# A change to a kernel

A Trainium2 kernel in Tile. Each change is traced through the code before it is run; then its result is given, and at the end why.

## The inputs

From the reference program:

~~~python
D_MODEL = 1024
BATCH = 1
SEQ = 1024
DEPTH = 1
MIX_WIDTH = D_MODEL
DIFF_WIDTH = MIX_WIDTH // 2
RET_WIDTH = MIX_WIDTH - DIFF_WIDTH
N_DIFF_HEADS = 4
DIFF_HEAD_DIM = DIFF_WIDTH // N_DIFF_HEADS // 2
DIFF_V_DIM = 2 * DIFF_HEAD_DIM
N_RET_HEADS = 4
RET_HEAD_DIM = RET_WIDTH // N_RET_HEADS
D_FF = 4 * D_MODEL
Q_BLOCK = 128
RET_CHUNK = 128
NORM_EPS = 1e-5
IN_WIDTH = 3 * DIFF_WIDTH + 4 * RET_WIDTH
kernel_name = "hybrid_diffattn_retention_block"
_first_inputs = setup_inputs
_narrow_inputs = setup_inputs
_drawn_inputs = setup_inputs
def setup_inputs(seed: int = 0) -> dict:
    key = jax.random.key(seed)
    ks = jax.random.split(key, 16)
    f32 = jnp.float32
    def nrm(k, shape, scale):
        return jax.random.normal(k, shape, f32) * scale
    return {
        "x": nrm(ks[0], (BATCH, SEQ, D_MODEL), 1.0),
        "norm1_g": 1.0 + nrm(ks[1], (DEPTH, D_MODEL), 0.02),
        "w_in": nrm(ks[2], (DEPTH, D_MODEL, IN_WIDTH), D_MODEL ** -0.5),
        "lambda_q1": nrm(ks[3], (DEPTH, DIFF_HEAD_DIM), 0.1),
        "lambda_k1": nrm(ks[4], (DEPTH, DIFF_HEAD_DIM), 0.1),
        "lambda_q2": nrm(ks[5], (DEPTH, DIFF_HEAD_DIM), 0.1),
        "lambda_k2": nrm(ks[6], (DEPTH, DIFF_HEAD_DIM), 0.1),
        "diff_norm_g": 1.0 + nrm(ks[7], (DEPTH, DIFF_V_DIM), 0.02),
        "ret_norm_g": 1.0 + nrm(ks[8], (DEPTH, RET_WIDTH), 0.02),
        "w_out": nrm(ks[9], (DEPTH, MIX_WIDTH, D_MODEL), MIX_WIDTH ** -0.5),
        "norm2_g": 1.0 + nrm(ks[10], (DEPTH, D_MODEL), 0.02),
        "w_up": nrm(ks[11], (DEPTH, D_MODEL, D_FF), D_MODEL ** -0.5),
        "w_down": nrm(ks[12], (DEPTH, D_FF, D_MODEL), D_FF ** -0.5),
        "final_norm_g": 1.0 + nrm(ks[13], (D_MODEL,), 0.02),
    }
def setup_inputs(seed=0):
    import zlib
    import numpy as np
    out = dict(_first_inputs(seed))
    spreads = {}
    factors = {'lambda_q1': 4.024,
     'lambda_k1': 2.917,
     'lambda_q2': 8.0,
     'diff_norm_g': 5.299,
     'ret_norm_g': 7.959,
     'norm2_g': 3.582,
     'final_norm_g': 2.733}
    for name, (base, spread) in spreads.items():
        noise = np.random.default_rng([zlib.crc32(name.encode()), seed]).standard_normal(out[name].shape)
        drawn = base * np.exp(spread * noise) if base else spread * noise
        out[name] = __import__('jax').numpy.asarray(drawn.astype(out[name].dtype))
    for name, factor in factors.items():
        out[name] = (out[name] * factor).astype(out[name].dtype)
    return out
def setup_inputs(seed=0):
    out = dict(_narrow_inputs(seed))
    wider = {'lambda_q2': 12.0, 'diff_norm_g': 3.99, 'ret_norm_g': 4.05, 'final_norm_g': 3.07}
    for name, times in wider.items():
        mean = out[name].mean()
        out[name] = (mean + times * (out[name] - mean)).astype(out[name].dtype)
    return out
def setup_inputs(seed=0):
    import zlib
    import numpy as np
    out = dict(_drawn_inputs(seed))
    spreads = {}
    factors = {'lambda_q2': 8.0}
    for name, (base, spread) in spreads.items():
        noise = np.random.default_rng([zlib.crc32(name.encode()), seed]).standard_normal(out[name].shape)
        drawn = base * np.exp(spread * noise) if base else spread * noise
        out[name] = __import__('jax').numpy.asarray(drawn.astype(out[name].dtype))
    for name, factor in factors.items():
        out[name] = (out[name] * factor).astype(out[name].dtype)
    return out
~~~

## The kernel

This version passes the check below.

~~~python
import math
from contextlib import ExitStack
import numpy as np
import concourse.bass as bass
import concourse.tile as tile
from concourse import mybir
from concourse._compat import with_exitstack
F32 = mybir.dt.float32
F32R = mybir.dt.float32r
AF = mybir.ActivationFunctionType
ALU = mybir.AluOpType
P = 128
S = 1024
D = 1024
NB = S // P
KC = D // P
DFF = 4096
NFU = DFF // P
NH = 4
EPS = 1e-5
LAMBDA_INIT = 0.8 - 0.6 * math.exp(-0.3 * 0)
MASKED = -1.0e30
WARM = 10
SLOTS = {"x": 16, "raw": 5, "pair": 12, "m": 5, "p": 4, "tab": 2}
@with_exitstack
def hybrid_block_kernel(
    ctx: ExitStack,
    tc: tile.TileContext,
    xT: bass.AP,
    x: bass.AP,
    w_in: bass.AP,
    w_out: bass.AP,
    w_up: bass.AP,
    w_down: bass.AP,
    gains: bass.AP,
    gf: bass.AP,
    lam_vecs: bass.AP,
    consts: bass.AP,
    decay: bass.AP,
    out: bass.AP,
):
    nc = tc.nc
    PSUM = bass.MemoryType.PSUM
    const = ctx.enter_context(tc.tile_pool(name="const", bufs=1))
    small = ctx.enter_context(tc.tile_pool(name="small", bufs=3))
    wst = ctx.enter_context(tc.tile_pool(name="wst", bufs=1))
    big = ctx.enter_context(tc.tile_pool(name="big", bufs=1))
    psU = ctx.enter_context(tc.tile_pool(name="psU", bufs=2, space=PSUM))
    psS = ctx.enter_context(tc.tile_pool(name="psS", bufs=2, space=PSUM))
    psT = ctx.enter_context(tc.tile_pool(name="psT", bufs=2, space=PSUM))
    def f(t):
        return t.bitcast(F32)
    def slot(tag, name, shape=(P, 1024), dt=F32):
        return big.tile(list(shape), dt, tag=tag, name=name, bufs=SLOTS[tag])
    def tiny(name, n=1):
        return small.tile([P, n], F32, name=name, tag=f"t{n}", bufs=12 if n < 4 else 6)
    def bank(name):
        return psU.tile([P, 512], F32, tag="u", name=name)
    def banks(name):
        return psS.tile([P, S], F32, tag="s", name=name)
    def tbank(name):
        return psT.tile([P, 512], F32, tag="t", name=name)
    def half(i):
        return slice(i * 512, i * 512 + 512)
    def blk(i):
        return slice(i * P, i * P + P)
    def split(hi, lo, src, lo_eng=None):
        nc.scalar.activation(hi, src, AF.Copy)
        (lo_eng or nc.vector).tensor_tensor(lo, src, f(hi), op=ALU.subtract)
    def weight_tiles(name, pool=None):
        raw = wst.tile([P, 1024], F32, tag="wraw", name=f"{name}_raw", bufs=2)
        if pool is None:
            hi = wst.tile([P, 1024], F32R, tag="whi", name=f"{name}_hi", bufs=2)
            lo = wst.tile([P, 1024], F32R, tag="wlo", name=f"{name}_lo", bufs=2)
        else:
            hi, lo = (slot(pool[i], f"{name}_{i}", dt=F32R) for i in range(2))
        return raw, hi, lo
    def weight(src, name, pool=None):
        raw, hi, lo = weight_tiles(name, pool)
        dst = raw if len(src.shape) == 2 else raw.rearrange("p (a b) -> p a b", a=src.shape[1])
        nc.sync.dma_start(dst, src)
        split(hi, lo, raw, nc.gpsimd)
        return hi, lo
    def rsqrt_mean(dst, ssum, n, tmp):
        nc.vector.tensor_scalar(tmp, ssum, 1.0 / n, EPS, op0=ALU.mult, op1=ALU.add)
        nc.gpsimd.tensor_tensor(dst, tmp, nhalf[:, : dst.shape[-1]], op=ALU.pow)
    gains_sb = const.tile([P, 24], F32, name="gains_sb")
    nc.sync.dma_start(gains_sb, gains)
    g1 = gains_sb[:, 0:8]
    dng = const.tile([P, 1], F32, name="dng")
    nc.vector.tensor_scalar(dng, gains_sb[:, 8:9], 1.0 - LAMBDA_INIT, None, op0=ALU.mult)
    rng = gains_sb[:, 9:13]
    g2c = gains_sb[:, 13:21]
    ident = const.tile([P, P], F32, name="ident")
    maskM = const.tile([P, P], F32, name="maskM")
    ones = const.tile([P, P], F32, name="ones")
    nc.gpsimd.memset(ones, 1.0)
    nhalf = const.tile([P, NB], F32, name="nhalf")
    nc.gpsimd.memset(nhalf, -0.5)
    warm = tbank("warm")
    for i in range(WARM):
        nc.tensor.matmul(warm[:, blk(0)], ones, ones, start=True, stop=True)
    xg_hi = [slot("x", f"xg_hi{c}", dt=F32R) for c in range(KC)]
    xg_lo = [slot("x", f"xg_lo{c}", dt=F32R) for c in range(KC)]
    x_raw = [slot("pair", f"xTraw{c}") for c in range(KC)]
    w_units = {u: weight_tiles(f"w_in{u}") for u in (0, 4)}
    def load_x(c, lo_=0, n=S):
        cs = slice(lo_, lo_ + n)
        raw, hi, lo = x_raw[c][:, cs], xg_hi[c][:, cs], xg_lo[c][:, cs]
        nc.sync.dma_start(raw, xT[blk(c), cs])
        nc.scalar.activation(hi, raw, AF.Copy, scale=g1[:, c : c + 1])
        nc.vector.scalar_tensor_tensor(
            lo, raw, g1[:, c : c + 1], f(hi), op0=ALU.mult, op1=ALU.subtract
        )
    def load_w(u, i):
        ws_ = slice(i * 256, i * 256 + 256)
        raw, hi, lo = (t[:, ws_] for t in w_units[u])
        nc.sync.dma_start(raw, w_in[u, :, ws_])
        split(hi, lo, raw, nc.gpsimd)
    load_w(0, 0)
    load_x(0, 0, 512)
    load_w(4, 0)
    load_x(0, 512, 512)
    load_x(1)
    for i in range(1, 4):
        load_w(0, i)
        load_w(4, i)
        load_x(2 * i)
        load_x(2 * i + 1)
    w_units = {u: w_units[u][1:] for u in w_units}
    nc.sync.dma_start(ident, consts[:, 1152:1280])
    ss1 = const.tile([P, NB], F32, name="ss1")
    rstd1 = const.tile([P, NB], F32, name="rstd1")
    rstdB = slot("tab", "rstdB")
    for hf in range(2):
        for b in range(hf * 4, hf * 4 + 4):
            xb = slot("pair", f"xb{b}")
            nc.sync.dma_start(xb, x[blk(b), :])
            nc.scalar.activation(xb, xb, AF.Square, accum_out=ss1[:, b : b + 1])
        if hf == 0:
            w_units[8] = weight(w_in[8], "w_in8", ("p", "p"))
        ts = slice(hf * 4, hf * 4 + 4)
        rsqrt_mean(rstd1[:, ts], ss1[:, ts], D, tiny("ms", 4))
        diag = slot("pair", f"diag{hf}", (P, 4, P))
        for i in range(4):
            b = hf * 4 + i
            nc.vector.tensor_scalar(diag[:, i, :], ident, rstd1[:, b : b + 1], None, op0=ALU.mult)
        pb = tbank(f"rstdB_ps{hf}")
        nc.tensor.matmul(pb, ones, diag.rearrange("p a b -> p (a b)"), start=True, stop=True)
        nc.scalar.activation(rstdB[:, half(hf)], pb, AF.Copy)
    tabD = slot("tab", "tabD")
    nc.sync.dma_start(tabD, consts[:, 0:1024])
    nc.sync.dma_start(maskM, consts[:, 1024:1152])
    lv = slot("p", "lv", (P, 4, 64))
    nc.sync.dma_start(lv, lam_vecs.partition_broadcast(P))
    ld = const.tile([P, 2], F32, name="ld")
    lj = slot("p", "lj", (P, 64))
    for i in range(2):
        nc.vector.tensor_tensor_reduce(
            lj, lv[:, 2 * i, :], lv[:, 2 * i + 1, :], 1.0, 0.0, ALU.mult, ALU.add, ld[:, i : i + 1]
        )
    le = const.tile([P, 2], F32, name="le")
    nc.scalar.activation(le, ld, AF.Exp)
    neglam = const.tile([P, 1], F32, name="neglam")
    nc.vector.tensor_tensor(neglam, le[:, 1:2], le[:, 0:1], op=ALU.subtract)
    nc.vector.tensor_scalar(neglam, neglam, -LAMBDA_INIT, None, op0=ALU.add)
    def proj_matmuls(ps, w, hf, c):
        whi, wlo = w
        for a, r, first, last in (
            (whi, xg_hi, c == 0, False),
            (whi, xg_lo, False, False),
            (wlo, xg_hi, False, c == KC - 1),
        ):
            nc.tensor.matmul(ps, a[:, blk(c)], r[c][:, half(hf)], start=first, stop=last)
    def evacuate(dst, ps, tab, scale):
        if scale is None:
            nc.vector.tensor_tensor(dst, ps, tab, op=ALU.mult)
        else:
            nc.vector.scalar_tensor_tensor(dst, ps, scale, tab, op0=ALU.mult, op1=ALU.mult)
    def unit(u, dst, key, row=None, scale=None):
        w = weight(w_in[u], f"w_in{u}")
        t = slot("raw", f"proj{u}")
        tab = rstdB
        if row is not None:
            tab = t
            nc.sync.dma_start(t, decay[row : row + 1, :].partition_broadcast(P))
            nc.vector.tensor_tensor(t, t, rstdB, op=ALU.mult)
        for hf in range(2):
            ps = bank(f"pj{u}_{hf}")
            for c in range(KC):
                proj_matmuls(ps, w, hf, c)
                if c % 2 and c < KC - 1:
                    yield
            evacuate(t[:, half(hf)], ps, tab[:, half(hf)], scale)
            if hf == 1:
                dst[key] = t
            yield
    def q_scale(h):
        return 2.0 ** (8.0 * (h + 1) / NH) / 8.0
    raws = [dict() for _ in range(2 * NH)]
    def projections():
        for h in range(1, NH):
            yield from unit(h, raws[h], "q", scale=q_scale(h))
            yield from unit(4 + h, raws[h], "k")
            yield from unit(8 + h, raws[h], "v")
        for h in range(NH):
            d = raws[NH + h]
            yield from unit(16 + h, d, "k", row=4 + h)
            yield from unit(12 + h, d, "q", row=h)
            yield from unit(20 + h, d, "v")
            yield from unit(24 + h, d, "g")
    def pair(src, name):
        hi, lo = slot("pair", f"{name}_hi", dt=F32R), slot("pair", f"{name}_lo", dt=F32R)
        split(hi, lo, src)
        return hi, lo
    def to_tokens(src, hi_of, lo_of, name):
        for g in range(2):
            pt = tbank(f"{name}_tr{g}")
            for i in range(4):
                nc.tensor.transpose(pt[:, blk(i)], src[:, blk(g * 4 + i)], ident)
            p4 = pt.rearrange("p (a b) -> p a b", a=4)
            nc.scalar.activation(hi_of(g), p4, AF.Copy)
            nc.vector.tensor_tensor(lo_of(g), p4, f(hi_of(g)), op=ALU.subtract)
    def values(src, name):
        vs = [slot("pair", f"{name}_{g}", (P, 4, 2, P), F32R) for g in range(2)]
        to_tokens(src, lambda g: vs[g][:, :, 0, :], lambda g: vs[g][:, :, 1, :], name)
        return lambda j: vs[j // 4][:, j % 4, :, :].rearrange("p a b -> p (a b)")
    def attention(h, mix):
        slope = 2.0 ** (-8.0 * (h + 1) / NH)
        d = raws[h]
        lower, upper = slice(0, 64), slice(64, 128)
        qt, kt = d.pop("q"), d.pop("k")
        qs = [slot("pair", f"q{h}_{m}", dt=F32R) for m in range(2)]
        ks = [slot("pair", f"k{h}_{m}", dt=F32R) for m in range(2)]
        klo = slot("pair", f"klo{h}", dt=F32R)
        for m, (own, other) in enumerate(((lower, upper), (upper, lower))):
            nc.scalar.activation(qs[m][own, :], qt[own, :], AF.Copy)
            nc.vector.tensor_tensor(
                qs[m][other, :], qt[own, :], f(qs[m][own, :]), op=ALU.subtract
            )
            nc.scalar.activation(ks[m][own, :], kt[own, :], AF.Copy)
            nc.vector.tensor_copy(ks[m][other, :], f(ks[m][own, :]))
            nc.vector.tensor_tensor(klo[own, :], kt[own, :], f(ks[m][own, :]), op=ALU.subtract)
        v = values(d.pop("v"), f"v{h}")
        o = slot("m", f"ao{h}", (P, NB, P))
        ss = tiny("ass", NB)
        rstd = tiny("arstd", NB)
        def scores(t):
            L = (t + 1) * P
            mx, sm = tiny("mx", 2), tiny("sm", 2)
            pm = []
            pss = [banks(f"sc{h}_{t}_{m}") for m in range(2)]
            for lo_ in range(0, L, 512):
                hs = slice(lo_, min(L, lo_ + 512))
                for m in range(2):
                    nc.tensor.matmul(
                        pss[m][:, hs], qs[m][:, blk(t)], ks[m][:, hs], start=True, stop=False
                    )
                for m, ms in enumerate((lower, upper)):
                    nc.tensor.matmul(
                        pss[m][:, hs], qs[m][ms, blk(t)], klo[ms, hs], start=False, stop=True
                    )
            for m in range(2):
                ps = pss[m]
                sb = slot("p", f"p{h}_{t}_{m}")
                nc.vector.tensor_tensor_reduce(
                    sb[:, :L], ps[:, :L], tabD[:, S - L : S], 1.0, -3.0e38,
                    ALU.add, ALU.max, mx[:, m : m + 1],
                )
                nm = tiny("nm")
                nc.vector.tensor_scalar(nm, mx[:, m : m + 1], -slope, None, op0=ALU.mult)
                nc.scalar.activation(
                    sb[:, :L], sb[:, :L], AF.Exp, bias=nm, scale=slope, accum_out=sm[:, m : m + 1]
                )
                pm.append(sb)
            rs = tiny("rs", 2)
            nc.vector.reciprocal(rs, sm)
            cc = tiny("cc")
            nc.vector.tensor_scalar(
                cc, rs[:, 1:2], sm[:, 0:1], neglam, op0=ALU.mult, op1=ALU.mult
            )
            nc.vector.scalar_tensor_tensor(
                pm[0][:, :L], pm[1][:, :L], cc, pm[0][:, :L], op0=ALU.mult, op1=ALU.add
            )
            return pm[0], rs
        def to_keys(t, A):
            parts = []
            for g0 in range(0, t + 1, 4):
                n = min(4, t + 1 - g0)
                pt = tbank(f"at{h}_{t}_{g0}")
                for i in range(n):
                    nc.tensor.transpose(pt[:, blk(i)], A[:, blk(g0 + i)], ident)
                a2 = slot("pair", f"a{h}_{t}_{g0}", (P, 2, 512), F32R)
                ahi, alo = a2[:, 0, : n * P], a2[:, 1, : n * P]
                nc.scalar.activation(ahi, pt[:, : n * P], AF.Copy)
                nc.vector.tensor_tensor(alo, pt[:, : n * P], f(ahi), op=ALU.subtract)
                parts += [(ahi[:, blk(i)], alo[:, blk(i)]) for i in range(n)]
            return parts
        def weighted(t, parts, rs):
            po = tbank(f"av{h}_{t}")
            for j, (ahi, alo) in enumerate(parts):
                nc.tensor.matmul(po[:, :256], ahi, v(j), start=(j == 0), stop=False)
                nc.tensor.matmul(po[:, :256], alo, v(j), start=False, stop=(j == t))
            o1 = small.tile([P, P], F32, name="o1", tag="o", bufs=2)
            nc.scalar.activation(o1, po[:, P:256], AF.Copy, scale=rs[:, 0:1])
            nc.vector.scalar_tensor_tensor(
                o[:, t, :], po[:, 0:P], rs[:, 0:1], o1, op0=ALU.mult, op1=ALU.add
            )
            oj = small.tile([P, P], F32, name="oj", tag="oj", bufs=1)
            nc.scalar.activation(oj, o[:, t, :], AF.Square, accum_out=ss[:, t : t + 1])
        def finish(g):
            gs = slice(g * 4, g * 4 + 4)
            rsqrt_mean(rstd[:, gs], ss[:, gs], P, tiny("ams", 4))
            pt = tbank(f"amt{h}_{g}")
            for i in range(4):
                t = g * 4 + i
                nc.scalar.activation(o[:, t, :], o[:, t, :], AF.Copy, scale=rstd[:, t : t + 1])
                nc.tensor.transpose(pt[:, blk(i)], o[:, t, :], ident)
            nc.scalar.activation(mix[:, half(g)], pt, AF.Copy, scale=dng)
        yield 3
        ahead = scores(0)
        yield 2
        for n in range(len(late)):
            late.pop(0)()
        for t in range(NB):
            A, rs = ahead
            if t + 1 < NB:
                ahead = scores(t + 1)
            parts = to_keys(t, A)
            yield 1.4
            weighted(t, parts, rs)
            if t == 5:
                finish(0)
            yield 1.2
        late.append(lambda: finish(1))
    def retention(h, mix):
        d = raws[NH + h]
        kt = d.pop("k")
        khi, klo = pair(kt, f"k_r{h}")
        qt = d.pop("q")
        qs = [slot("pair", f"q_r{h}_{g}", (P, 4, 2, P), F32R) for g in range(2)]
        for g in range(2):
            q4 = qt[:, half(g)].rearrange("p (a b) -> p a b", a=4)
            split(qs[g][:, :, 0, :], qs[g][:, :, 1, :], q4)
        kd = [slot("pair", f"kd{h}_{i}", (P, NB, P), F32R) for i in range(2)]
        to_tokens(
            kt,
            lambda g: kd[0][:, g * 4 : g * 4 + 4, :],
            lambda g: kd[1][:, g * 4 : g * 4 + 4, :],
            f"kd{h}",
        )
        yield 1.5
        v = values(d.pop("v"), f"v_r{h}")
        yield 2
        gt = d.pop("g")
        sg = slot("tab", f"sg{h}")
        nc.scalar.activation(sg, gt, AF.Sigmoid)
        nc.vector.tensor_tensor(gt, gt, sg, op=ALU.mult)
        o = slot("m", f"ro{h}", (P, NB, P))
        ss = tiny("rss", NB)
        rstd = tiny("rrstd", NB)
        pst = banks(f"state{h}")
        def steps():
            st = None
            step = 0
            for g in range(2):
                ps = banks(f"rs{h}_{g}")
                for i in range(4):
                    c = g * 4 + i
                    q2 = qs[g][:, i, :, :].rearrange("p a b -> p (a b)")
                    o2 = i * 256
                    nc.tensor.matmul(
                        ps[:, o2 : o2 + 256], khi[:, blk(c)], q2, start=(i % 2 == 0), stop=False,
                        skip_group_check=True,
                    )
                    nc.tensor.matmul(
                        ps[:, o2 : o2 + P], klo[:, blk(c)], q2[:, :P], start=False, stop=True,
                        skip_group_check=True,
                    )
                p4 = ps.rearrange("p (a t b) -> p a t b", a=4, t=2)
                w = slot("tab", f"rw{h}_{g}", (P, 4, P))
                nc.scalar.activation(w, p4[:, :, 1, :], AF.Copy)
                nc.vector.tensor_tensor(w, p4[:, :, 0, :], w, op=ALU.add)
                nc.vector.tensor_tensor(
                    w, w, maskM.unsqueeze(1).to_broadcast([P, 4, P]), op=ALU.mult
                )
                a2 = slot("pair", f"ra{h}_{g}", (P, 2, 512), F32R)
                ahi, alo = a2[:, 0, :], a2[:, 1, :]
                split(ahi, alo, w.rearrange("p a b -> p (a b)"))
                yield step
                step += 1
                for i in range(4):
                    c = g * 4 + i
                    po = tbank(f"rp{h}_{c}")[:, :256]
                    if c:
                        for a in range(2):
                            nc.tensor.matmul(po, qs[g][:, i, a, :], st, start=(a == 0), stop=False)
                    nc.tensor.matmul(po, ahi[:, blk(i)], v(c), start=(c == 0), stop=False)
                    nc.tensor.matmul(po, alo[:, blk(i)], v(c), start=False, stop=True)
                    if c < NB - 1:
                        for a in range(2):
                            nc.tensor.matmul(
                                pst[:, :256], kd[a][:, c, :], v(c),
                                start=(c == 0 and a == 0), stop=(a == 1), skip_group_check=True,
                            )
                        s1 = small.tile([P, P], F32, name="s1", tag="s1", bufs=1)
                        nc.scalar.activation(s1, pst[:, P:256], AF.Copy)
                        nc.vector.tensor_tensor(s1, pst[:, :P], s1, op=ALU.add)
                        st = small.tile([P, 256], F32R, name="st", bufs=2, tag="st")
                        split(st[:, :P], st[:, P:], s1)
                    o1 = small.tile([P, P], F32, name="o1", tag="o", bufs=2)
                    nc.scalar.activation(o1, po[:, P:256], AF.Copy)
                    nc.vector.tensor_tensor(o[:, c, :], po[:, 0:P], o1, op=ALU.add)
                    oj = small.tile([P, P], F32, name="oj", tag="oj", bufs=1)
                    nc.scalar.activation(oj, o[:, c, :], AF.Square, accum_out=ss[:, c : c + 1])
                    yield step
                    step += 1
        def finish(g):
            gs = slice(g * 4, g * 4 + 4)
            rsqrt_mean(rstd[:, gs], ss[:, gs], P, tiny("rms", 4))
            pt2 = tbank(f"rmt{h}_{g}")
            for i in range(4):
                c = g * 4 + i
                nc.scalar.activation(o[:, c, :], o[:, c, :], AF.Copy, scale=rstd[:, c : c + 1])
                nc.tensor.transpose(pt2[:, blk(i)], o[:, c, :], ident)
            nc.vector.scalar_tensor_tensor(
                mix[:, half(g)], pt2, rng[:, h : h + 1], gt[:, half(g)], op0=ALU.mult, op1=ALU.mult
            )
        for step in steps():
            yield 3 if step in (0, 5) else 2.25
            if step == 0:
                for n in range(len(late)):
                    late.pop(0)()
            if step == 6:
                finish(0)
        if h < NH - 1:
            late.append(lambda: finish(1))
        else:
            finish(1)
    mixes = {}
    mix_parts = {}
    x1 = {}
    def out_pass(th, ch):
        two = banks(f"op{th}{ch}")
        ps = [two[:, half(0)], two[:, half(1)], bank(f"op{th}{ch}_2"), bank(f"op{th}{ch}_3")]
        for hd in range(2 * NH):
            if hd % 2 == 0:
                src = w_out[hd * P : hd * P + 256, half(ch)].rearrange("(i p) c -> p i c", p=P)
                whi, wlo = weight(src, f"w_out{th}{ch}{hd}")
            if ch == 0:
                m2 = slot("x", f"mx{hd}_{th}", (P, 2, 512), F32R)
                split(m2[:, 0, :], m2[:, 1, :], mixes[hd][:, half(th)])
                mix_parts[hd, th] = (m2[:, 0, :], m2[:, 1, :])
            mhi, mlo = mix_parts[hd, th]
            ws_ = half(hd % 2)
            for b in range(4):
                for m, r, first, last in (
                    (mhi, whi, hd == 0, False),
                    (mlo, whi, False, False),
                    (mhi, wlo, False, hd == 2 * NH - 1),
                ):
                    nc.tensor.matmul(ps[b], m[:, blk(b)], r[:, ws_], start=first, stop=last)
            yield
        for b in range(4):
            xb = x1[th * 4 + b][:, half(ch)]
            nc.vector.tensor_tensor(xb, ps[b], xb, op=ALU.add)
    ps0 = {}
    for hf in range(2):
        ps0[8, hf] = bank(f"pj8_{hf}")
    for u in (0, 4):
        t = banks(f"pj{u}")
        ps0[u, 0], ps0[u, 1] = t[:, half(0)], t[:, half(1)]
    for c in range(KC):
        for u in (0, 4):
            for hf in range(2):
                proj_matmuls(ps0[u, hf], w_units[u], hf, c)
    for u, key, scale in ((0, "q", q_scale(0)), (4, "k", None)):
        t = slot("raw", f"proj{u}")
        for hf in range(2):
            evacuate(t[:, half(hf)], ps0[u, hf], rstdB[:, half(hf)], scale)
        raws[0][key] = t
    t = slot("raw", "proj8")
    for hf in range(2):
        for c in range(KC):
            proj_matmuls(ps0[8, hf], w_units[8], hf, c)
        evacuate(t[:, half(hf)], ps0[8, hf], rstdB[:, half(hf)], None)
    raws[0]["v"] = t
    filler = projections()
    def fill(n=1):
        for _ in range(n):
            next(filler, None)
    def need(h, keys):
        while not all(k in raws[h] for k in keys):
            next(filler)
    late = []
    owed = 8
    def run(chain, rate=1):
        nonlocal owed
        for eighths in chain:
            owed += eighths * rate
            if owed >= 1:
                fill(int(owed))
                owed -= int(owed)
    for h in range(NH):
        need(h, "qkv")
        mixes[h] = slot("m", f"mix{h}")
        run(attention(h, mixes[h]))
    for h in range(NH):
        need(NH + h, "qkvg")
        mixes[NH + h] = slot("p", f"mix{NH + h}")
        if h == NH - 1:
            fill(100)
            filler = out_pass(0, 0)
            owed = 0.5
            run(retention(h, mixes[NH + h]), 0.25)
        else:
            run(retention(h, mixes[NH + h]))
    for b in range(NB):
        x1[b] = slot("raw" if b < 4 else "pair", f"x1_{b}")
        nc.sync.dma_start(x1[b], x[blk(b), :])
    fill(100)
    hh, hl = {}, {}
    ss2 = const.tile([P, NB], F32, name="ss2")
    r2 = const.tile([P, NB], F32, name="r2")
    def second_norm(th):
        for c in range(KC):
            if c % 2 == 0:
                hi2 = slot("x", f"hh{th}{c}", (P, 2, 512), F32R)
                lo2 = slot("x", f"hl{th}{c}", (P, 2, 512), F32R)
            hi, lo = hi2[:, c % 2, :], lo2[:, c % 2, :]
            pt = tbank(f"hT{th}_{c}")
            for i in range(4):
                nc.tensor.transpose(pt[:, blk(i)], x1[th * 4 + i][:, blk(c)], ident)
            nc.scalar.activation(hi, pt, AF.Copy, scale=g2c[:, c : c + 1])
            nc.vector.scalar_tensor_tensor(
                lo, pt, g2c[:, c : c + 1], f(hi), op0=ALU.mult, op1=ALU.subtract
            )
            hh[th, c], hl[th, c] = hi, lo
            yield
        for b in range(th * 4, th * 4 + 4):
            junk = slot("pair", f"sq2_{b}")
            nc.scalar.activation(junk, x1[b], AF.Square, accum_out=ss2[:, b : b + 1])
        ts = slice(th * 4, th * 4 + 4)
        nc.vector.tensor_scalar(r2[:, ts], ss2[:, ts], 1.0 / D, EPS, op0=ALU.mult, op1=ALU.add)
        nc.vector.reciprocal(r2[:, ts], r2[:, ts])
        yield
    w_ups, ups, ws = {}, {}, {}
    def up(u, hf):
        if hf == 0:
            ups[u] = slot("m", f"up_hi{u}", dt=F32R), slot("p", f"up_lo{u}", dt=F32R)
        whi, wlo = w_ups[u]
        ps = bank(f"up{u}_{hf}")
        for c in range(KC):
            hi, lo = hh[hf, c], hl[hf, c]
            for a, r, first, last in (
                (whi, hi, c == 0, False),
                (whi, lo, False, False),
                (wlo, hi, False, c == KC - 1),
            ):
                nc.tensor.matmul(ps, a[:, blk(c)], r, start=first, stop=last)
        t = slot("pair", f"relu{u}_{hf}", (P, 512))
        nc.scalar.activation(t, ps, AF.Relu)
        nc.scalar.activation(t, t, AF.Square)
        split(ups[u][0][:, half(hf)], ups[u][1][:, half(hf)], t)
    def down_matmuls(ps, us, b, hf):
        hs = half(hf)
        for k, u in enumerate(us):
            (uhi, ulo), (whi, wlo) = ups[u], ws[u]
            for a, r, first, stop in (
                (uhi, whi, k == 0, False),
                (ulo, whi, False, False),
                (uhi, wlo, False, k == len(us) - 1),
            ):
                nc.tensor.matmul(ps, a[:, blk(b)], r[:, hs], start=first, stop=stop)
    def down(us, b):
        ps = banks(f"dn{us[0]}_{b}")
        for hf in range(2):
            down_matmuls(ps[:, half(hf)], us, b, hf)
        nc.vector.scalar_tensor_tensor(
            x1[b], ps, r2[:, b : b + 1], x1[b], op0=ALU.mult, op1=ALU.add
        )
    def last_down(us, b):
        halves = [half(0), half(1)] if b == NB - 1 else [slice(0, D)]
        ssum = tiny("sf", 2)
        junk = slot("pair", f"sqf{b}")
        if len(halves) == 1:
            down(us, b)
        for hf, hs in enumerate(halves):
            if len(halves) == 2:
                ps = bank(f"dl{b}_{hf}")
                down_matmuls(ps, us, b, hf)
                nc.vector.scalar_tensor_tensor(
                    x1[b][:, hs], ps, r2[:, b : b + 1], x1[b][:, hs], op0=ALU.mult, op1=ALU.add
                )
            nc.scalar.activation(
                junk[:, hs], x1[b][:, hs], AF.Square, accum_out=ssum[:, hf : hf + 1]
            )
        mf, rf = tiny("mf"), tiny("rf")
        if len(halves) == 2:
            nc.vector.tensor_tensor(ssum[:, 0:1], ssum[:, 0:1], ssum[:, 1:2], op=ALU.add)
        rsqrt_mean(rf, ssum[:, 0:1], D, mf)
        y = slot("m", f"y{b}")
        for hs in halves:
            nc.vector.scalar_tensor_tensor(
                y[:, hs], x1[b][:, hs], rf, gfB[:, hs], op0=ALU.mult, op1=ALU.mult
            )
            nc.sync.dma_start(out[blk(b), hs], y[:, hs])
    def load_up(u):
        if u < NFU:
            w_ups[u] = weight(w_up[u], f"w_up{u}")
    def load_down(u):
        if u < NFU:
            ws[u] = weight(w_down[blk(u), :], f"w_dn{u}", ("pair", "tab" if u % 2 else "pair"))
    for _ in out_pass(0, 1):
        pass
    filler = second_norm(0)
    for ch in range(2):
        for n, _ in enumerate(out_pass(1, ch)):
            fill(n % 2)
    fill()
    load_up(0)
    load_up(1)
    filler = second_norm(1)
    up(0, 0)
    fill(2)
    up(1, 0)
    fill(100)
    load_down(0)
    load_down(1)
    up(0, 1)
    up(1, 1)
    load_up(2)
    gfB = slot("raw", "gfB")
    nc.sync.dma_start(gfB, gf.partition_broadcast(P))
    for c in range(1, NFU // 2 + 1):
        us = (2 * c - 2, 2 * c - 1)
        for b in range(NB):
            (down if c < NFU // 2 else last_down)(us, b)
            if b == 0:
                load_up(2 * c + 1)
            elif b == 2:
                load_down(2 * c)
            elif b == 4:
                load_down(2 * c + 1)
            elif b == 6:
                load_up(2 * c + 2)
            if b % 2 == 1 and c < NFU // 2:
                up(2 * c + b // 4, b // 2 % 2)
def _constants():
    i = np.arange(P)[:, None]
    c = np.arange(S)[None, :]
    dist = (c - (S - P) - i).astype(np.float64)
    tabD = np.where(dist <= 0, dist, MASKED)
    mask = (np.arange(P)[:, None] <= np.arange(P)[None, :]).astype(np.float64)
    consts = np.concatenate([tabD, mask, np.eye(P)], axis=1).astype(np.float32)
    log_g = np.log1p(-np.exp2(-5.0 - np.arange(NH, dtype=np.float64)))[:, None]
    pos = np.arange(S, dtype=np.float64)[None, :]
    decay = np.concatenate(
        [np.exp(log_g * pos), np.exp(-log_g * pos) * P**-0.5], axis=0
    ).astype(np.float32)
    return consts, decay
def _arrays(inputs):
    a = {k: np.asarray(v) for k, v in inputs.items()}
    x = a["x"][0]
    w_in = a["w_in"][0]
    nu = w_in.shape[1] // P
    def units(w):
        n = w.shape[1] // P
        return w.reshape(KC, P, n, P).transpose(2, 1, 0, 3).reshape(n, P, D)
    gains = np.zeros((P, 24), np.float32)
    gains[:, 0:8] = a["norm1_g"][0].reshape(KC, P).T
    gains[:, 8] = a["diff_norm_g"][0]
    gains[:, 9:13] = a["ret_norm_g"][0].reshape(NH, P).T
    gains[:, 13:21] = a["norm2_g"][0].reshape(KC, P).T
    consts, decay = _constants()
    lam = np.stack([a[f"lambda_{n}"][0] for n in ("q1", "k1", "q2", "k2")])
    arrays = {
        "xT": x.T,
        "x": x,
        "w_in": units(w_in),
        "w_out": a["w_out"][0],
        "w_up": units(a["w_up"][0]),
        "w_down": a["w_down"][0],
        "gains": gains,
        "gf": a["final_norm_g"],
        "lam_vecs": lam,
        "consts": consts,
        "decay": decay,
    }
    return {k: np.ascontiguousarray(v) for k, v in arrays.items()}
def kernel(**inputs):
    import concourse.bacc as bacc
    from concourse.bass_utils import run_bass_kernel_spmd
    arrays = _arrays(inputs)
    nc = bacc.Bacc("TRN2", target_bir_lowering=False, num_devices=1)
    args = {
        k: nc.dram_tensor(f"in_{k}", v.shape, mybir.dt.from_np(v.dtype), kind="ExternalInput").ap()
        for k, v in arrays.items()
    }
    out = nc.dram_tensor("out_y", (S, D), F32, kind="ExternalOutput").ap()
    with tile.TileContext(nc) as tc:
        hybrid_block_kernel(tc, **args, out=out)
    r = run_bass_kernel_spmd(nc, [{f"in_{k}": v for k, v in arrays.items()}], core_ids=[0])
    return r.results[0]["out_y"].reshape(1, S, D)
~~~

## The check

Each version is built for the chip and then run in the instruction-level simulator with its race detector on. The run must end, and the outputs must be finite and agree with the reference within bounds. A version can fail by a data race, a semaphore race, a deadlock, NaN or inf, wrong values, a read of memory that it has not written, or a refusal by the build. The simulator fills memory that was never written with NaN and refuses most reads of bytes that still belong to an earlier tile. Tile gives a tile its slot at its first write; tiles of one tag take their slots in the order in which the code first writes them, while other ready work may be reordered; a deadlock over slots is found when the kernel is built. The race detector takes semaphore waits and drains, with what follows from them, as order. Queue order serves between TensorE's matmuls and transposes, except in the row-tile case below; on another engine it does not order a compute instruction's write after an earlier compute instruction's read, whatever the distance. It also counts as data races, when nothing orders them, two engines on one PSUM bank and 32-partition quadrant, reads included; two matmuls from different row tiles of one tiling mode into one bank and quadrant; and two Pool instructions in which different Q7 cores both read or both write the same 16 partitions, the cores being counted from each operand's start partition. A wait on an engine's compute instruction covers its earlier compute instructions. Most reads of SBUF or PSUM bytes last written under another tensor's name are refused, padding included.

## Change 1, to the kernel above

~~~diff
--- before.py
+++ after.py
@@ -43,6 +43,7 @@
     PSUM = bass.MemoryType.PSUM
     const = ctx.enter_context(tc.tile_pool(name="const", bufs=1))
     small = ctx.enter_context(tc.tile_pool(name="small", bufs=3))
+    dram = ctx.enter_context(tc.tile_pool(name="dram", bufs=1, space=bass.MemoryType.DRAM))
     wst = ctx.enter_context(tc.tile_pool(name="wst", bufs=1))
     big = ctx.enter_context(tc.tile_pool(name="big", bufs=1))
     psU = ctx.enter_context(tc.tile_pool(name="psU", bufs=2, space=PSUM))
@@ -519,133 +520,291 @@
         x1[b] = slot("raw" if b < 4 else "pair", f"x1_{b}")
         nc.sync.dma_start(x1[b], x[blk(b), :])
     fill(100)
-    hh, hl = {}, {}
-    ss2 = const.tile([P, NB], F32, name="ss2")
+    ss2 = const.tile([P, 2, NB], F32, name="ss2")
     r2 = const.tile([P, NB], F32, name="r2")
+    x1_dram = [dram.tile([P, D], F32, name=f"x1d{b}", tag=f"x1d{b}", bufs=1) for b in range(NB)]
+    hf32, hops = {}, {}
+    def squares(th, ch):
+        for b in range(th * 4, th * 4 + 4):
+            junk = slot("tab", f"sq2_{b}_{ch}", (P, 512))
+            nc.scalar.activation(
+                junk, x1[b][:, half(ch)], AF.Square, accum_out=ss2[:, ch, b : b + 1]
+            )
+    def h_operand(name, src2, tag):
+        hi = slot(tag, f"h{name}_hi", (P, 2, 512), F32R)
+        lo = slot(tag, f"h{name}_lo", (P, 2, 512), F32R)
+        split(hi, lo, src2)
+        return hi, lo
     def second_norm(th):
-        for c in range(KC):
-            if c % 2 == 0:
-                hi2 = slot("x", f"hh{th}{c}", (P, 2, 512), F32R)
-                lo2 = slot("x", f"hl{th}{c}", (P, 2, 512), F32R)
-            hi, lo = hi2[:, c % 2, :], lo2[:, c % 2, :]
-            pt = tbank(f"hT{th}_{c}")
-            for i in range(4):
-                nc.tensor.transpose(pt[:, blk(i)], x1[th * 4 + i][:, blk(c)], ident)
-            nc.scalar.activation(hi, pt, AF.Copy, scale=g2c[:, c : c + 1])
+        ts = slice(th * 4, th * 4 + 4)
+        nc.vector.tensor_tensor(ss2[:, 0, ts], ss2[:, 0, ts], ss2[:, 1, ts], op=ALU.add)
+        rsqrt_mean(r2[:, ts], ss2[:, 0, ts], D, tiny("n2", 4))
+        xn = []
+        for b in range(th * 4, th * 4 + 4):
+            t = slot("pair", f"xn{b}")
+            nc.vector.tensor_scalar(t, x1[b], r2[:, b : b + 1], None, op0=ALU.mult)
+            nc.sync.dma_start(x1_dram[b], x1[b])
+            xn.append(t)
+        yield
+        for kk in range(2):
+            for cp in range(2):
+                t2 = slot("pair" if th == 0 else "m" if kk == 0 else "p", f"hf{th}{kk}{cp}", (P, 2, 512))
+                for i in range(2):
+                    c = kk * 4 + cp * 2 + i
+                    pt = tbank(f"hT{th}_{c}")
+                    for j in range(4):
+                        nc.tensor.transpose(pt[:, blk(j)], xn[j][:, blk(c)], ident)
+                    nc.scalar.activation(t2[:, i, :], pt, AF.Copy, scale=g2c[:, c : c + 1])
+                hf32[kk, th, cp] = t2
+                if th == 0 or kk == 1:
+                    hops[f"B{kk + 1}{th + 1}", cp] = h_operand(f"B{kk + 1}{th + 1}_{cp}", t2, "x")
+                yield
+    def h_sums(cp):
+        b11, b21 = hf32[0, 0, cp], hf32[1, 0, cp]
+        b12, b22 = hf32[0, 1, cp], hf32[1, 1, cp]
+        sub = ALU.subtract
+        nc.vector.tensor_tensor(b11, b12, b11, op=sub)
+        hops["T1", cp] = h_operand(f"T1_{cp}", b11, "pair")
+        nc.vector.tensor_tensor(b12, b22, b12, op=sub)
+        nc.vector.tensor_tensor(b22, b22, b11, op=sub)
+        hops["T2", cp] = h_operand(f"T2_{cp}", b22, "x")
+        hops["T3", cp] = h_operand(f"T3_{cp}", b12, "pair")
+        nc.vector.tensor_tensor(b21, b21, b22, op=sub)
+        hops["T4", cp] = h_operand(f"T4_{cp}", b21, "pair")
+    NP = NFU // 2
+    U_KEYS = ("A11", "S1", "S2", "S4", "S3", "A12", "A22")
+    u_dram = {
+        (k, g): dram.tile([P, 2, 512], F32, name=f"ud_{k}_{g}", tag=f"ud_{k}_{g}", bufs=1)
+        for k in U_KEYS
+        for g in range(NP // 2)
+    }
+    def w_ops(p):
+        ra, rb = (slot("raw", f"wu{2 * p + i}") for i in range(2))
+        nc.sync.dma_start(ra, w_up[2 * p])
+        nc.sync.dma_start(rb, w_up[2 * p + 1])
+        ops = {}
+        hi, lo = (wst.tile([P, 1024], F32R, tag=f"w{n}", name=f"aa_{n}{p}", bufs=2) for n in ("hi", "lo"))
+        split(hi, lo, ra)
+        ops["A11"], ops["A12"] = (hi[:, half(0)], lo[:, half(0)]), (hi[:, half(1)], lo[:, half(1)])
+        yield ops
+        sb = slot("tab", f"ws{p}")
+        tt = nc.vector.tensor_tensor
+        s1, s2 = sb[:, half(1)], sb[:, half(0)]
+        tt(s1, rb[:, half(0)], rb[:, half(1)], op=ALU.add)
+        tt(s2, s1, ra[:, half(0)], op=ALU.subtract)
+        hi, lo = (wst.tile([P, 1024], F32R, tag=f"w{n}", name=f"ss_{n}{p}", bufs=2) for n in ("hi", "lo"))
+        split(hi, lo, sb)
+        ops["S2"], ops["S1"] = (hi[:, half(0)], lo[:, half(0)]), (hi[:, half(1)], lo[:, half(1)])
+        yield
+        tt(rb[:, half(0)], ra[:, half(0)], rb[:, half(0)], op=ALU.subtract)
+        s3 = slot("m", f"s3_{p}", (P, 2, 512), F32R)
+        split(s3[:, 0, :], s3[:, 1, :], rb[:, half(0)])
+        ops["S3"] = s3[:, 0, :], s3[:, 1, :]
+        hi, lo = (wst.tile([P, 1024], F32R, tag="wraw", name=f"as_{n}{p}", bufs=2) for n in ("hi", "lo"))
+        split(hi[:, half(0)], lo[:, half(0)], rb[:, half(1)])
+        ops["A22"] = hi[:, half(0)], lo[:, half(0)]
+        yield
+        tt(ra[:, half(1)], ra[:, half(1)], s2, op=ALU.subtract)
+        split(hi[:, half(1)], lo[:, half(1)], ra[:, half(1)])
+        ops["S4"] = hi[:, half(1)], lo[:, half(1)]
+        yield
+    def up_product(ps, a, bname, first=True, last=True):
+        ahi, alo = a
+        for c in range(4):
+            bhi, blo = (t[:, c % 2, :] for t in hops[bname, c // 2])
+            for l, r, f_, s_ in (
+                (ahi, bhi, c == 0, False),
+                (ahi, blo, False, False),
+                (alo, bhi, False, c == 3),
+            ):
+                nc.tensor.matmul(
+                    ps, l[:, blk(c)], r, start=first and f_, stop=s_, skip_group_check=True
+                )
+    up_state = {}
+    def up_head(p):
+        gen = w_ops(p)
+        ops = next(gen)
+        X = bank(f"upX{p}")
+        YW = banks(f"upYW{p}")
+        Y, W = YW[:, half(0)], YW[:, half(1)]
+        up_product(X, ops["A11"], "B11")
+        sc = slot("m" if p == 1 else "raw", f"s{p}", (P, 2, 512))
+        nc.scalar.activation(sc[:, 0, :], X, AF.Copy)
+        up_product(Y, ops["A12"], "B21")
+        ca = slot("p", f"ca{p}")
+        nc.vector.tensor_tensor(ca[:, half(0)], Y, sc[:, 0, :], op=ALU.add)
+        up_state[p] = gen, ops, X, W, sc, ca
+    def up_middle(p):
+        gen, ops, X, W, sc, ca = up_state[p]
+        next(gen)
+        up_product(X, ops["S2"], "T2", first=False)
+        nc.scalar.activation(sc[:, 1, :], X, AF.Copy)
+        up_product(W, ops["S1"], "T1")
+        next(gen)
+        up_product(X, ops["S3"], "T3", first=False)
+        nc.scalar.activation(sc[:, 0, :], X, AF.Copy)
+        nc.vector.tensor_tensor(ca[:, half(1)], W, sc[:, 0, :], op=ALU.add)
+        next(gen)
+    def store(key, p, src):
+        nc.sync.dma_start(u_dram[key, p // 2][:, p % 2, :], src)
+    def relu2(t):
+        nc.scalar.activation(t, t, AF.Relu)
+        nc.scalar.activation(t, t, AF.Square)
+    def up_tail(p):
+        gen, ops, X, W, sc, ca = up_state.pop(p)
+        Z = tbank(f"upZ{p}")
+        up_product(Z, ops["A22"], "T4")
+        cb = slot("m", f"cb{p}")
+        nc.vector.tensor_tensor(cb[:, half(0)], Z, sc[:, 0, :], op=ALU.add)
+        up_product(W, ops["S4"], "B22", first=False)
+        nc.vector.tensor_tensor(cb[:, half(1)], W, sc[:, 1, :], op=ALU.add)
+        relu2(ca)
+        store("A11", p, ca[:, half(0)])
+        store("A22", p, ca[:, half(1)])
+        relu2(cb)
+        store("A12", p, cb[:, half(0)])
+        tt = nc.vector.tensor_tensor
+        a11, a22, a12, a21 = ca[:, half(0)], ca[:, half(1)], cb[:, half(0)], cb[:, half(1)]
+        sa = slot("m", f"sa{p}")
+        sb = slot("p", f"sb{p}")
+        s1, s2, s4 = sa[:, half(0)], sa[:, half(1)], sb[:, half(0)]
+        tt(s1, a21, a22, op=ALU.add)
+        store("S1", p, s1)
+        tt(s2, s1, a11, op=ALU.subtract)
+        store("S2", p, s2)
+        tt(s4, a12, s2, op=ALU.subtract)
+        store("S4", p, s4)
+        tt(sb[:, half(1)], a11, a21, op=ALU.subtract)
+        store("S3", p, sb[:, half(1)])
+    t12 = {}
+    def down_right(key, g):
+        def load(k, n):
+            t = slot("raw", f"dw{key}{g}{k}{n}", (P, 2, 512))
+            nc.sync.dma_start(t, w_down[k, n, g].rearrange("p (a b) -> p a b", a=2))
+            return t
+        sub = ALU.subtract
+        tt = nc.vector.tensor_tensor
+        if key == "B11":
+            return load(0, 0)
+        if key == "T1":
+            b12, b11 = load(0, 1), load(0, 0)
+            t12[g] = t = slot("pair", f"t1_{g}", (P, 2, 512))
+            tt(t, b12, b11, op=sub)
+            return t
+        if key == "T2":
+            b22, t = load(1, 1), t12[g]
+            tt(t, b22, t, op=sub)
+            return t
+        if key == "B22":
+            return load(1, 1)
+        if key == "T3":
+            b22, b12 = load(1, 1), load(0, 1)
+            tt(b12, b22, b12, op=sub)
+            return b12
+        if key == "B21":
+            return load(1, 0)
+        b21 = load(1, 0)
+        tt(b21, b21, t12[g], op=sub)
+        return b21
+    def down_ops(akey, bkey, g):
+        a = slot("raw", f"da{akey}{g}", (P, 2, 512))
+        nc.sync.dma_start(a, u_dram[akey, g])
+        ops = []
+        for n, src in (("a", a), ("b", down_right(bkey, g))):
+            hi = slot("x", f"d{n}hi{akey}{g}", (P, 2, 512), F32R)
+            lo = slot("x", f"d{n}lo{akey}{g}", (P, 2, 512), F32R)
+            split(hi, lo, src)
+            ops += [hi, lo]
+        return ops
+    def down_matmuls(ps, ops, b, first, last):
+        ahi, alo, bhi, blo = ops
+        for j in range(2):
+            for l, r, f_, s_ in (
+                (ahi, bhi, j == 0, False),
+                (ahi, blo, False, False),
+                (alo, bhi, False, j == 1),
+            ):
+                nc.tensor.matmul(
+                    ps, l[:, j, blk(b)], r[:, j, :],
+                    start=first and f_, stop=last and s_, skip_group_check=True,
+                )
+    def add_to(b, hf, ps):
+        xb = x1[b][:, half(hf)]
+        nc.vector.tensor_tensor(xb, ps, xb, op=ALU.add)
+    def final_norm(b):
+        junk = slot("raw", f"sqf{b}")
+        ssum, mf, rf = tiny("sf"), tiny("mf"), tiny("rf")
+        nc.scalar.activation(junk, x1[b], AF.Square, accum_out=ssum)
+        rsqrt_mean(rf, ssum, D, mf)
+        y = slot("raw", f"y{b}")
+        for hf in range(2):
             nc.vector.scalar_tensor_tensor(
-                lo, pt, g2c[:, c : c + 1], f(hi), op0=ALU.mult, op1=ALU.subtract
+                y[:, half(hf)], x1[b][:, half(hf)], rf, gfB[:, half(hf)], op0=ALU.mult, op1=ALU.mult
             )
-            hh[th, c], hl[th, c] = hi, lo
-            yield
-        for b in range(th * 4, th * 4 + 4):
-            junk = slot("pair", f"sq2_{b}")
-            nc.scalar.activation(junk, x1[b], AF.Square, accum_out=ss2[:, b : b + 1])
-        ts = slice(th * 4, th * 4 + 4)
-        nc.vector.tensor_scalar(r2[:, ts], ss2[:, ts], 1.0 / D, EPS, op0=ALU.mult, op1=ALU.add)
-        nc.vector.reciprocal(r2[:, ts], r2[:, ts])
-        yield
-    w_ups, ups, ws = {}, {}, {}
-    def up(u, hf):
-        if hf == 0:
-            ups[u] = slot("m", f"up_hi{u}", dt=F32R), slot("p", f"up_lo{u}", dt=F32R)
-        whi, wlo = w_ups[u]
-        ps = bank(f"up{u}_{hf}")
-        for c in range(KC):
-            hi, lo = hh[hf, c], hl[hf, c]
-            for a, r, first, last in (
-                (whi, hi, c == 0, False),
-                (whi, lo, False, False),
-                (wlo, hi, False, c == KC - 1),
-            ):
-                nc.tensor.matmul(ps, a[:, blk(c)], r, start=first, stop=last)
-        t = slot("pair", f"relu{u}_{hf}", (P, 512))
-        nc.scalar.activation(t, ps, AF.Relu)
-        nc.scalar.activation(t, t, AF.Square)
-        split(ups[u][0][:, half(hf)], ups[u][1][:, half(hf)], t)
-    def down_matmuls(ps, us, b, hf):
-        hs = half(hf)
-        for k, u in enumerate(us):
-            (uhi, ulo), (whi, wlo) = ups[u], ws[u]
-            for a, r, first, stop in (
-                (uhi, whi, k == 0, False),
-                (ulo, whi, False, False),
-                (uhi, wlo, False, k == len(us) - 1),
-            ):
-                nc.tensor.matmul(ps, a[:, blk(b)], r[:, hs], start=first, stop=stop)
-    def down(us, b):
-        ps = banks(f"dn{us[0]}_{b}")
-        for hf in range(2):
-            down_matmuls(ps[:, half(hf)], us, b, hf)
-        nc.vector.scalar_tensor_tensor(
-            x1[b], ps, r2[:, b : b + 1], x1[b], op0=ALU.mult, op1=ALU.add
-        )
-    def last_down(us, b):
-        halves = [half(0), half(1)] if b == NB - 1 else [slice(0, D)]
-        ssum = tiny("sf", 2)
-        junk = slot("pair", f"sqf{b}")
-        if len(halves) == 1:
-            down(us, b)
-        for hf, hs in enumerate(halves):
-            if len(halves) == 2:
-                ps = bank(f"dl{b}_{hf}")
-                down_matmuls(ps, us, b, hf)
-                nc.vector.scalar_tensor_tensor(
-                    x1[b][:, hs], ps, r2[:, b : b + 1], x1[b][:, hs], op0=ALU.mult, op1=ALU.add
-                )
-            nc.scalar.activation(
-                junk[:, hs], x1[b][:, hs], AF.Square, accum_out=ssum[:, hf : hf + 1]
-            )
-        mf, rf = tiny("mf"), tiny("rf")
-        if len(halves) == 2:
-            nc.vector.tensor_tensor(ssum[:, 0:1], ssum[:, 0:1], ssum[:, 1:2], op=ALU.add)
-        rsqrt_mean(rf, ssum[:, 0:1], D, mf)
-        y = slot("m", f"y{b}")
-        for hs in halves:
-            nc.vector.scalar_tensor_tensor(
-                y[:, hs], x1[b][:, hs], rf, gfB[:, hs], op0=ALU.mult, op1=ALU.mult
-            )
-            nc.sync.dma_start(out[blk(b), hs], y[:, hs])
-    def load_up(u):
-        if u < NFU:
-            w_ups[u] = weight(w_up[u], f"w_up{u}")
-    def load_down(u):
-        if u < NFU:
-            ws[u] = weight(w_down[blk(u), :], f"w_dn{u}", ("pair", "tab" if u % 2 else "pair"))
+            nc.sync.dma_start(out[blk(b), half(hf)], y[:, half(hf)])
     for _ in out_pass(0, 1):
         pass
+    squares(0, 0)
+    squares(0, 1)
     filler = second_norm(0)
     for ch in range(2):
         for n, _ in enumerate(out_pass(1, ch)):
             fill(n % 2)
-    fill()
-    load_up(0)
-    load_up(1)
-    filler = second_norm(1)
-    up(0, 0)
-    fill(2)
-    up(1, 0)
+        squares(1, ch)
     fill(100)
-    load_down(0)
-    load_down(1)
-    up(0, 1)
-    up(1, 1)
-    load_up(2)
-    gfB = slot("raw", "gfB")
+    up_head(0)
+    up_head(1)
+    for _ in second_norm(1):
+        pass
+    for cp in range(2):
+        h_sums(cp)
+    for p in range(NP):
+        up_middle(p)
+        if p and p + 1 < NP:
+            up_head(p + 1)
+        up_tail(p)
+    for b in range(NB):
+        x1[b] = slot("m" if b < 5 else "p", f"x1r{b}")
+        nc.sync.dma_start(x1[b], x1_dram[b])
+    gfB = slot("tab", "gfB")
     nc.sync.dma_start(gfB, gf.partition_broadcast(P))
-    for c in range(1, NFU // 2 + 1):
-        us = (2 * c - 2, 2 * c - 1)
-        for b in range(NB):
-            (down if c < NFU // 2 else last_down)(us, b)
-            if b == 0:
-                load_up(2 * c + 1)
-            elif b == 2:
-                load_down(2 * c)
-            elif b == 4:
-                load_down(2 * c + 1)
-            elif b == 6:
-                load_up(2 * c + 2)
-            if b % 2 == 1 and c < NFU // 2:
-                up(2 * c + b // 4, b // 2 % 2)
+    plan = (
+        ("A11", "B11", "X", True, ((0, 0),)),
+        ("S1", "T1", "Y", True, ((1, 1),)),
+        ("S2", "T2", "X", False, ((0, 1),)),
+        ("S4", "B22", "Y", False, ((0, 1),)),
+        ("S3", "T3", "X", False, ((1, 0), (1, 1))),
+        ("A12", "B21", "Y", True, ((0, 0),)),
+        ("A22", "T4", "X", True, ((1, 0),)),
+    )
+    NG = NP // 2
+    LAST = 4
+    ps = {}
+    for i, (ak, bk, which, fresh, adds) in enumerate(plan):
+        if fresh:
+            if which == "X":
+                t = [banks(f"dX{i}_{n}") for n in range(2)]
+                ps[which] = [t[b // 2][:, half(b % 2)] for b in range(4)]
+            else:
+                ps[which] = [bank(f"dY{i}_0"), bank(f"dY{i}_1"), tbank(f"dY{i}_2"), tbank(f"dY{i}_3")]
+        tail = i == len(plan) - 1
+        kept = []
+        for g in range(NG):
+            ops = down_ops(ak, bk, g)
+            if tail and g >= NG - LAST:
+                kept.append((g, ops))
+                continue
+            for b in range(4):
+                down_matmuls(ps[which][b], ops, b, fresh and g == 0, g == NG - 1)
+        for b in range(4):
+            for g, ops in kept:
+                down_matmuls(ps[which][b], ops, b, False, g == NG - 1)
+            for th, hf in adds:
+                add_to(th * 4 + b, hf, ps[which][b])
+            if i == len(plan) - 2:
+                final_norm(b)
+            elif tail:
+                final_norm(4 + b)
 def _constants():
     i = np.arange(P)[:, None]
     c = np.arange(S)[None, :]
@@ -680,7 +839,7 @@
         "w_in": units(w_in),
         "w_out": a["w_out"][0],
         "w_up": units(a["w_up"][0]),
-        "w_down": a["w_down"][0],
+        "w_down": a["w_down"][0].reshape(NFU // 4, 2, 2, P, 2, 512).transpose(2, 4, 0, 3, 1, 5).reshape(2, 2, NFU // 4, P, 1024),
         "gains": gains,
         "gf": a["final_norm_g"],
         "lam_vecs": lam,
~~~

### Trace

1. Diff, hunk by hunk.
- A DRAM pool `dram` is added.
- `ss2` becomes [P, 2, NB]. `x1_dram` gets eight DRAM tiles, and `squares` uses tag `tab`.
- `h_operand` makes two [P, 2, 512] F32R tiles, 4 KiB each, under a passed tag.
- `second_norm` is rewritten: `xn` in `pair`, `hf…` in `pair`/`m`/`p`, operands in `x`.
- `h_sums` is new, with operands in `pair` and `x`.
- `w_ops`, `up_product`, `up_head`, `up_middle` and `up_tail` replace `up`. They use `raw`, `tab`, `m`, `p`, `whi`/`wlo`/`wraw`, `psU`, `psS` and `psT`.
- `u_dram` holds 7 x 8 DRAM tiles. `down_right`, `down_ops`, `down_matmuls`, `add_to`, `final_norm` and the `plan` loop replace the down part.
- `w_down` is reordered on the host to [2, 2, 8, 128, 1024]. `SLOTS` is untouched.

2. Is the algebra right? `T1 = B12 - B11`, `T2 = B22 - T1`, `T3 = B22 - B12`, and `tt(b21, b21, t12[g], op=sub)` gives T4 = B21 - T2. With S1 = A21 + A22, S2 = S1 - A11, S3 = A11 - A21 and S4 = A12 - S2, this is the seven-product Winograd form with T4's sign flipped, so M4 is added. In `up_head`, `ca` half 0 is A11·B11 + A12·B21. X then gains S2·T2 and S3·T3, and W holds S1·T1 and later S4·B22. The four sums agree with the form. The host transpose yields (k half, n half, group, partition, 2·512), which matches `w_down[k, n, g]`. The algebra holds.

3. Norm scale: the old code applied 1/(mean+eps) after the squared relu. The new code scales `x1` by rsqrt before the up product. relu(r·z)² = r²·relu(z)², so the two are equal.

4. `squares(0, 0)` and `squares(0, 1)` read `x1[0..3]` after `out_pass(0, 0)` and `out_pass(0, 1)`. Each fills its own column of `ss2`, and both are summed in `second_norm`. For th = 1, `squares(1, ch)` follows each pass. No unwritten column is read.

5. Tag `x`, 16 slots, while `out_pass(1, 0)` interleaves with `second_norm(0)`: `mx{hd}_1` takes 8, and B11 and B21 take 2 keys x 2 cp x 2 tiles = 8. The th = 0 `mx` tiles have had their last read in `out_pass(0, 1)`. Later B22 takes 4 and T2 takes 4, replacing the 8 `mx` tiles. Final load: B11 4 + B21 4 + B22 4 + T2 4 = 16. It fits exactly, because no source of these splits lies in `x`.

6. Tag `raw`, 5 slots, at the two heads: wu0, wu1, `s0`, wu2 and wu3 make 5, and `s1` goes to `m` (`"m" if p == 1 else "raw"`). `x1[0..3]` lay in `raw`, but their last readers, the `xn` multiply and the DMA to `x1_dram`, belong to `second_norm(0)`, which `fill(100)` exhausts. This closes.

7. Tags `m` and `p` during `second_norm(1)`: `m` holds `s1`, `hf100` and `hf101` = 3 of 5. `p` holds `ca0`, `ca1`, `hf110` and `hf111` = 4 of 4. PSUM there: `psU` has X0 and X1, `psS` has YW0 and YW1, and `psT` is left for the transposes. That is enough.

8. Tag `pair`, 12 slots, up to `h_sums`. `x1[4..7]` take 4 and xn0-3 take 4. `hf000`, `hf001`, `hf010` and `hf011` take 4, since the line picks `"pair" if th == 0`. Total 12. For th = 1, xn4-7 replace xn0-3, which ended with the th = 0 transposes; still 12. After `second_norm(1)`, `x1[4..7]` and xn4-7 can all be released, leaving the four `hf0..` tiles and 8 free slots.

9. `h_sums(0)`: T1_0 takes hi and lo (2), T3_0 takes 2 and T4_0 takes 2, all in `pair`; T2_0 goes to `x`. Live: 4 + 6 = 10 at most. `hf000` (holding T1) ends after `tt(b22, b22, b11)` and the T1 split. `hf010` (b21, holding T4) ends after its split. Once they go: `hf001`, `hf011` and 6 operands = 8 live.

10. `h_sums(1)`: T1_1 brings 10 live. `hf001` is last read by `nc.vector.tensor_tensor(b22, b22, b11, op=sub)`, and its release brings 9. T3_1 brings 11: `hf011` plus 10 operand tiles. Next comes `hops["T4", cp] = h_operand(f"T4_{cp}", b21, "pair")` with b21 = `hf32[1, 0, 1]` = `hf011`. `split` first writes hi with `nc.scalar.activation(hi, src, AF.Copy)`, which takes the twelfth slot. Then lo is first written by `tensor_tensor(lo, src, f(hi), ...)`, which needs a thirteenth.

11. Can any of the twelve be released before that write? `hf011` is `src` of that very instruction, so it lasts until the instruction is done. The hi tile is also its input. T1_0, T1_1, T3_0, T3_1 and T4_0 are read by `up_product(W, ops["S1"], "T1")`, `up_product(X, ops["S3"], "T3", first=False)` and `up_product(Z, ops["A22"], "T4")`. `c // 2` visits both cp values, for every p from 0 to 15, and all of those calls are written after `h_sums`. The T4 product itself needs T4_1, so the last readers of T4_0 cannot finish first. Moreover `up_middle` runs on through p = 15, whose heads and tails depend on earlier tails that need T4_1.

12. Could the order of first writes avoid this? Tiles of one tag are first written in code order, and T4_1 lo is the last of the twelve operands. Reordering other work frees nothing, since the twelve operands and their own source must coexist: 13 tiles for `SLOTS["pair"] = 12`. `SLOTS` is not in the diff. The slot wait therefore waits on itself.

13. Remaining places, briefly. `w_ops` puts F32R tiles under `wraw` at the same 4 KiB. In `w_ops` the `as_` pair takes both `wraw` slots per p, and its last readers are in `up_tail(p)`, before the next `up_middle`. GpSimd gets no PSUM operand, since the new `split` calls use VectorE on SBUF. The accumulation groups of X and W resume with `first=False` after a ScalarE or VectorE read, and `start` is set only on the first product in that bank. No fault in the accumulation groups would be met before step 10, because a slot deadlock is found at build.

14. Weighing: the algebra, the `x`, `raw`, `m` and `p` slots and the PSUM banks look consistent. The `pair` demand of 13 against 12 at T4_1 lo is certain on every schedule. Forecast: the build should stop with a deadlock over slots in `h_sums(1)`.

Verdict before the run: it deadlocks (chance of passing: 5 in 100).

### Result

The version deadlocked.

~~~text
DeadlockException: Deadlock detected!
Tile as_hi1_5810 (needed by I-5812, InstActivation from kernel.py::69) is waiting for a slot of tag 'wraw' of pool 'wst' (bufs=2); all of that tag's slots are held by as_hi0_5708, as_lo0_5709.
Tile hT4_1_lo_5669 (needed by I-5671, InstTensorTensor from kernel.py::70) is waiting for a slot of tag 'pair' of pool 'big' (bufs=12); all of that tag's slots are held by hT1_0_hi_5633, hT1_0_lo_5634, hT1_1_hi_5653, hT1_1_lo_5654, hT3_0_hi_5643, hT3_0_lo_5644, hT3_1_hi_5663, hT3_1_lo_5664, hT4_0_hi_5648, hT4_0_lo_5649, hT4_1_hi_5668, hf011_5361.
Tile s2_5853 (needed by I-5854, InstActivation from kernel.py::632) is waiting for a slot of tag 'raw' of pool 'big' (bufs=5); all of that tag's slots are held by s0_5502, wu2_5518, wu3_5519, wu4_5831, wu5_5832.
If the tiles on a line above must be live at the same time, raise bufs= for their tag or give some of them another tag.
  line 860, in kernel: with tile.TileContext(nc) as tc:
~~~

## Trying a fix

Steps 10 to 12 found this fault: `hT4_1_lo_5669` is the thirteenth `pair` tile, and its source `hf011_5361` holds one of the twelve. The `wraw` and `raw` lines follow, since `up_tail(0)` must release `as_hi0_5708`, `as_lo0_5709` and `s0_5502`. Tag `tab` can spare one slot.

~~~diff
--- before.py
+++ after.py
@@ -531,7 +531,7 @@
                 junk, x1[b][:, half(ch)], AF.Square, accum_out=ss2[:, ch, b : b + 1]
             )
-    def h_operand(name, src2, tag):
+    def h_operand(name, src2, tag, lo_tag=None):
         hi = slot(tag, f"h{name}_hi", (P, 2, 512), F32R)
-        lo = slot(tag, f"h{name}_lo", (P, 2, 512), F32R)
+        lo = slot(lo_tag or tag, f"h{name}_lo", (P, 2, 512), F32R)
         split(hi, lo, src2)
         return hi, lo
@@ -571,5 +571,5 @@
         hops["T3", cp] = h_operand(f"T3_{cp}", b12, "pair")
         nc.vector.tensor_tensor(b21, b21, b22, op=sub)
-        hops["T4", cp] = h_operand(f"T4_{cp}", b21, "pair")
+        hops["T4", cp] = h_operand(f"T4_{cp}", b21, "pair", "tab" if cp else "pair")
     NP = NFU // 2
     U_KEYS = ("A11", "S1", "S2", "S4", "S3", "A12", "A22")
~~~

`pair` now peaks at 12: eleven operands and `hf011`. The T4_1 lo tile keeps one of two `tab` slots until the last `up_tail`, so `ws{p}` has one slot; its last reader lies in the same `up_middle(p)`, before the next `ws`. `gfB` comes after all tails. No space is added. `up_tail(0)` then releases the `wraw` and `raw` holders. The remaining risk is a fault in the later phases that the deadlock hid, or the error of the seven-product sums. Chance of passing: 80 in 100.

The patched version passed the check.

The run confirms that twelve `pair` slots suffice once T4_1's lo lies in `tab`, and that the `wraw` and `raw` waits go with them; the patched version was not run on a chip. The patch cures the fault and keeps the change whole. It gives up one of the two `tab` slots through the up phase, so `ws{p+1}` can no longer overlap `ws{p}`. Moving T4_1's hi instead of lo would free as many `pair` slots; no run tested that.

## Why change 1 failed

Tile frees a slot only when the last use of its tile is done, so tiles that must be live together need as many slots as there are tiles. Before the change the squared-norm junk, the relu tiles and the down weights took turns in `pair`, with only `x1[4..7]` held throughout; the norm's operands lay in `x`. The change put operands that last through the whole up phase beside their own source.

On a chip. The build stops while the instructions are being ordered, so no program exists and nothing reaches a chip.

The trace in hindsight. Steps 10 to 12 decided it, and they hold: the twelve holders that they count are the twelve that the message lists. The range in step 11 follows from `NP = NFU // 2`. Step 13 put the last readers of the `as_` pair in `up_tail(p)`, which makes the `wraw` wait a consequence of the `pair` one.

To carry over. For each tag, count the tiles that must be live together at each first write, and compare with the tag's `bufs`. Where operands that live to the end of a loop share a tag with their own sources, the write of the last operand needs a look, with its source and its sibling still live.
